# A change to a kernel

A Trainium2 kernel in raw Bass. Each change is traced through the code before it is run; then its result is given, and at the end why.

## The inputs

From the reference program:

~~~python
D_MODEL = 1024
BATCH = 1
SEQ = 1024
DEPTH = 1
GLA_HEADS = 4
GLA_DK = 64
GLA_DV = 128
GLA_QK_DIM = GLA_HEADS * GLA_DK
GLA_V_DIM = GLA_HEADS * GLA_DV
GATE_RANK = 16
GATE_NORMALIZER = 16.0
CHUNK = 64
CONV_DIM = 512
CONV_WIDTH = 3
IN_SPLITS = (GLA_QK_DIM, GLA_QK_DIM, GLA_V_DIM, GLA_V_DIM, GATE_RANK, CONV_DIM, CONV_DIM, CONV_DIM)
IN_DIM = sum(IN_SPLITS)
MIX_DIM = GLA_V_DIM + CONV_DIM
FFN_HIDDEN = int(math.ceil(8 * D_MODEL / 3 / 256) * 256)
PLE_DIM = 256
NORM_EPS = 1e-6
D_MIX = D_MODEL
HEAD_DIM = 64
W_A = D_MIX // 4
W_B = D_MIX // 4
W_C = D_MIX - W_A - W_B
N_HEADS_A = W_A // HEAD_DIM
N_Q_HEADS = W_C // HEAD_DIM
GQA_GROUP = 4
N_KV_HEADS = N_Q_HEADS // GQA_GROUP
KV_W = N_KV_HEADS * HEAD_DIM
CHUNK_2 = 128
CONV_WIDTH_2 = 31
CONV_PAD = CONV_WIDTH_2 // 2
WINDOW = 128
BLOCK = 128
N_BUCKETS = 32
MAX_DISTANCE = 128
LN_EPS = 1e-5
NEG_INF = -1e30
DEEPNORM_ALPHA = (2 * DEPTH) ** 0.25
DEEPNORM_BETA = (8 * DEPTH) ** -0.25
def setup_inputs(seed=0):
    out = dict(first_inputs(seed))
    for name, value in second_inputs(seed + 1).items():
        if name != "x":
            out[name + "_2"] = value
    return out
def setup_inputs(seed=0):
    import zlib
    import numpy as np
    out = dict(_drawn_inputs(seed))
    spreads = {}
    factors = {'b_gate': 3.565,
     'gn_g': 3.135,
     'ln3_g': 8.0,
     'ln_in_b_2': 2.77,
     'gmlp_ln_g_2': 8.0,
     'gmlp_ln_b_2': 51.005,
     'b_spatial_2': 6.169,
     'conv_b_2': 8.0,
     'conv_ln_g_2': 8.0,
     'conv_ln_b_2': 39.028,
     'attn_sink_2': 64.0,
     'rel_bias_2': 5.439,
     'post_ln_b_2': 2.737}
    for name, (base, spread) in spreads.items():
        noise = np.random.default_rng([zlib.crc32(name.encode()), seed]).standard_normal(out[name].shape)
        drawn = base * np.exp(spread * noise) if base else spread * noise
        out[name] = __import__('jax').numpy.asarray(drawn.astype(out[name].dtype))
    for name, factor in factors.items():
        out[name] = (out[name] * factor).astype(out[name].dtype)
    return out
~~~

## The kernel

This version passes the check below. Parts that the changes do not touch are left out, as marked.

~~~python
import math
from contextlib import ExitStack
import concourse.bass as bass
from concourse import mybir
import numpy as np
F32 = mybir.dt.float32
F32R = mybir.dt.float32r
I32 = mybir.dt.int32
ALU = mybir.AluOpType
ACT = mybir.ActivationFunctionType
AX_X = mybir.AxisListType.X
P = 128
T = 1024
HT = 512
D = 1024
KT = D // P
SLOT = KT * P
GLA_H, DK, DV = 4, 64, 128
QK_TILES = GLA_H * DK // P
NCH = T // P
LEVELS = 7
GROUPS1 = 3
RANK = 16
# ... lines 24 to 29 left out
HEADS2, HD = 8, 64
NBLK = T // P
NBUCKET, WINDOW = 32, 128
BAND = 3 * P
NEG = -1e30
# ... lines 35 to 42 left out
NVEC = VEC["one"] + 1
GLA_TICKS, ATT_TICKS = 42, 6
CONSTS = 9
S_GATE = 0
S_KQ = 1
# ... lines 48 to 52 left out
S_PLE = S_PROJ + 2
S_IN2 = S_PLE + 8
# ... lines 55 to 58 left out
C_PROJ = C_FFN + 12 * GROUPS
C_PLE = C_PROJ + 8
C_IN2 = C_PLE + 8
C_OUT2 = C_IN2 + 22
class Tick:
    def __init__(self, eng, sem):
        self.eng, self.sem, self.base, self.k, self.i, self.per = eng, sem, 0, 0, None, 0
    def enter(self, i, per, start=0):
        self.base, self.k, self.i, self.per, self.start = self.base + self.k - start * per, 0, i, per, start
    def leave(self, times):
        assert self.k == self.per, (self.k, self.per)
        self.base, self.k, self.i = self.base + self.per * (self.start + times), 0, None
# ... lines 71 to 79 left out
def build(nc, x_t, p_t, weights, vec, w_gate_up, consts, masks, onehot, window, rel_bias, w_sp, rows, b_sp, bias_scratch,
          out):
    with ExitStack() as ctx:
        def sem(name):
            return ctx.enter_context(nc.semaphore(name))
# ... lines 85 to 89 left out
        A_hi, A_lo = at("A_hi", 0, [P, KT, T], F32R), at("A_lo", 32, [P, KT, T], F32R)
        B_hi, B_lo = at("B_hi", 64, [P, KT, T], F32R), at("B_lo", 96, [P, KT, T], F32R)
# ... lines 92 to 94 left out
        R = at("R", 184, [P, T])
        sq = at("sq", 188, [P, 2, T])
        acc = at("acc", 196, [P, T])
        C0 = 200
        ident = at("ident", C0, [P, P])
        ones = at("ones", C0 + 0.5, [P, P])
        vecs = at("vecs", C0 + 1, [P, NVEC])
        tri = at("tri", C0 + 2, [P, P])
        wgu = at("wgu", C0 + 2.5, [RANK + 1, GLA_H * DK])
        lmask = at("lmask", C0 + 3.5, [P, LEVELS, P // 2], I32)
        dmask = at("dmask", C0 + 5.5, [P, P], I32)
        sgo = at("sgo", 128, [P, GLA_H, T])
        y = at("y", 144, [P, 4, T])
        qT, kT = at("qT", 64, [P, QK_TILES, T]), at("kT", 72, [P, QK_TILES, T])
        V = at("V", 80, [P, NCH, GLA_H * DV])
        bT = at("bT", 96, [P, QK_TILES, T])
        glT = at("glT", 104, [P, T])
# ... lines 112 to 115 left out
        E = at("E", 104, [P, LEVELS + 2, QK_TILES, P])
# ... lines 117 to 132 left out
        gs = at("gs", 112, [P, 2, T])
        acc2 = at("acc2", 120, [P, T])
# ... lines 135 to 150 left out
        bias = at("bias", 64, [P, HEADS2, BAND])
        sS = at("sS", 76, [P, 2, HEADS2, BAND])
        qs = at("qs", 100, [P, 2, 4, P])
        pT = at("pT", 104, [P, 2, 4, P])
        oN = at("oN", 108, [P, HEADS2 * HD])
        mx = at("mx", 110, [P, 2, HEADS2])
        nm = at("nm", 110.25, [P, 2, HEADS2])
        den = at("den", 110.5, [P, 2, HEADS2])
        es = at("es", 110.75, [P, 2, HEADS2])
        kw = at("kw", 112, [P, 2, BAND])
        oneh = at("oneh", 112, [NBUCKET, 512])
        relb = at("relb", 114, [NBUCKET, HEADS2])
        win = at("win", 115, [HEADS2, 512])
        fvec = at("fvec", 118, [HEADS2, 512])
        G = [ctx.enter_context(nc.psum_tensor(f"G{i}", [P, T], F32)) for i in range(2)]
        U = ctx.enter_context(nc.psum_tensor("U", [P, 4, HT], F32))
        U01 = U[:, 0:2, :].rearrange("p a n -> p (a n)")
        U23 = U[:, 2:4, :].rearrange("p a n -> p (a n)")
        S_bank = [U[:, 0, :], U[:, 1, :], G[1][:, 0:HT], G[1][:, HT:T]]
        vec_in, const_in, const2_in, bias_in, x_back, p_in, stored, fvec_out = map(
            sem, ("vec_in", "const_in", "const2_in", "bias_in", "x_back", "p_in", "stored", "fvec_out"))
        x_in = [sem(f"x_in{k}") for k in range(KT)]
        w_in = [sem(f"w_in{u}") for u in range(2)]
        w_hi_done, w_split, w_used = map(sem, ("w_hi_done", "w_split", "w_used"))
        acc_done = sem("acc_done")
        acc_free = [sem(f"acc_free{u}") for u in range(2)]
        op_hi, op_lo = sem("op_hi"), sem("op_lo")
# ... lines 178 to 184 stand in the diff
            sem, ("D_done", "E_done", "K_done", "kdt_done", "kdT_done", "lvl_done", "lvl_used"))
        o_done, kv_done, st_done, rt_done, on_done, ot_done, out_free, tap_done = map(
            sem, ("o_done", "kv_done", "st_done", "rt_done", "on_done", "ot_done", "out_free", "tap_done"))
        sa_done, hid_done, hid_hi, hid_lo, p_hi_done, p_lo_done, sg2_done, h_done = map(
            sem, ("sa_done", "hid_done", "hid_hi", "hid_lo", "p_hi_done", "p_lo_done", "sg2_done", "h_done"))
        part_done, mean_done, d_done, cen_done, var_done, n_done, x2_done = map(
            sem, ("part_done", "mean_done", "d_done", "cen_done", "var_done", "n_done", "x2_done"))
        yb_done, avt_done, avtok_done, bag_done, vrt_done, vn_done, mixa_done, ua_done, cvt_done, Vt_done = map(
            sem, ("yb_done", "avt_done", "avtok_done", "bag_done", "vrt_done", "vn_done", "mixa_done", "ua_done",
                  "cvt_done", "Vt_done"))
        csum_done, cstat, cmean, cd_done, csq, crt, cn_done, csilu, cs_done = map(
            sem, ("csum_done", "cstat", "cmean", "cd_done", "csq", "crt", "cn_done", "csilu", "cs_done"))
        qs_done, s_done, sb_done, nm_done, p_done, es_done, pt_done, pT_done, pv_done, oN_done, oT_done, yc_done = map(
            sem, ("qs_done", "s_done", "sb_done", "nm_done", "p_done", "es_done", "pt_done", "pT_done", "pv_done",
                  "oN_done", "oT_done", "yc_done"))
        fin_done = sem("fin_done")
        def tile(t, j):
            return t[:, bass.ds(j, 1), :].rearrange("p a n -> p (a n)")
        def levels(grp):
            return range(3 * grp, min(3 * grp + 3, LEVELS + 1))
        def col(name, j=0):
            return vecs[:, bass.ds(VEC[name] + j, 1)]
        def f(ap):
            return ap.bitcast(F32)
        bias_view = bass.AP(bias_scratch.tensor, P - 1, [[512 - 1, P], [P * 512, HEADS2], [1, BAND]])
        block = ctx.enter_context(nc.Block())
        @block.sync
# ... lines 212 to 221 stand in the diff
                    load(u, 2 * i + 2 + u)
            sp.wait_ge(w_split, SLOTS - 2)
            load(0, SLOTS - 1)
            for k in range(KT):
                sp.wait_ge(fin_done, k + 1)
                sp.dma_start(out[:, k * T:(k + 1) * T], h[:, k, :]).then_inc(stored, 16)
            sp.wait_ge(stored, 16 * KT)
        @block.gpsimd
        def _(pool):
            def split(u, s, first):
                pool.wait_ge(w_in[u], s * 8 + (16 if u == 0 else 8))
                if not first:
                    pool.wait_ge(w_used, s - 1)
                pool.nop(nofuse=True)
                pool.tensor_scalar(w_hi[:, u, :], raw[:, u, :], 1.0, None, ALU.mult).then_inc(w_hi_done, 1)
                pool.wait_ge(w_hi_done, s + 1)
                pool.tensor_tensor(w_lo[:, u, :], raw[:, u, :], f(w_hi[:, u, :]), ALU.subtract).then_inc(w_split, 1)
            split(0, 0, True)
            split(1, 1, True)
            with pool.Fori(0, (S_IN2 - 1) // 2) as i:
                for u in range(2):
                    split(u, 2 * i + 2 + u, False)
            def subtract_mean(n, m):
                pool.wait_ge(mean_done, n)
                for k in range(KT // 2, KT):
                    pool.tensor_tensor(h[:, k, :], h[:, k, :], m[:, :], ALU.subtract).then_inc(cen_done, 1)
# ... lines 248 to 254 left out
        def _(pe):
            def three(u, c, n, g, hi, lo, k, start, stop, first=False, last=None):
                wh, wl = w_hi[:, u, c * P:(c + 1) * P], w_lo[:, u, c * P:(c + 1) * P]
                for w, x, s0, s1 in ((wh, hi, start, False), (wh, lo, False, False), (wl, hi, False, stop)):
                    for b in range(2):
                        mm = pe.matmul(G[g][:, b * HT:(b + 1) * HT], w, x[:, k, b * HT:(b + 1) * HT], start=s0, stop=s1)
                        if first:
                            mm.then_inc(w_used, 1)
                            first = False
                if last is not None:
                    mm.then_inc(last, 1)
            def gemm(u, s, a, g, hi, lo, op=None, free=True, before=None):
                pe.wait_ge(w_split, s + 1)
                if free:
                    pe.wait_ge(acc_free[g], a)
                for k in range(KT):
                    if before is not None and k == 5:
                        before()
                    if op is not None:
                        pe.wait_ge(op_lo, op + k + 1)
                    three(u, k, KT, g, hi, lo, k, k == 0, k == KT - 1,
                          first=(k == 0 and not (isinstance(s, int) and s == 0)),
                          last=acc_done if k == KT - 1 else None)
            def gemm4(u, s, a, g, hi, lo, k0):
                pe.wait_ge(w_split, s + 1)
                for b in range(4):
                    gg = (g + b) % 2
                    pe.wait_ge(acc_free[gg], a + (g + b) // 2)
# ... lines 283 to 303 stand in the diff
            mm.then_inc(logit_done, 1)
            def turn_v(j):
                pe.wait_ge(acc_free[1], j + S_VG // 2 + 1)
                for c in range(NCH):
                    mm = pe.transpose(U01[:, c * P:(c + 1) * P], vT[:, c * P:(c + 1) * P], ident[:, :])
                mm.then_inc(vtr_done, 1)
            gemm(0, S_VG + 1, 3, 0, A_hi, A_lo)
            pe.wait_ge(la_done, 1)
            for j in range(QK_TILES):
                for c in range(NCH):
                    mm = pe.matmul(U[:, 2 * j + c // 4, c % 4 * P:(c % 4 + 1) * P], la[:, c, j * P:(j + 1) * P], tri[:, :],
                                   start=True, stop=True)
            mm.then_inc(cum_done, 1)
            pe.wait_ge(out_free, 1)
            turn_v(0)
            with pe.Fori(1, GLA_H) as j:
                gemm(1, 2 * j + S_VG, j + 2, 1, A_hi, A_lo)
                gemm(0, 2 * j + S_VG + 1, j + 3, 0, A_hi, A_lo)
                pe.wait_ge(V_done, j)
                turn_v(j)
            with pe.Fori(0, 2) as i:
                tiles_done = 0
                def project(count):
                    nonlocal tiles_done
                    for n, k in (divmod(x, KT) for x in range(tiles_done, tiles_done + count)):
                        u = (n + 1) % 2
                        if k == 0:
                            pe.wait_ge(w_split, 6 * i + S_CONV + n + 1)
                            pe.wait_ge(acc_free[u], 3 * i + (S_CONV + n) // 2)
                        three(u, k, KT, u, A_hi, A_lo, k, k == 0, k == KT - 1, first=(k == 0), last=acc_done if k == KT - 1 else None)
                    tiles_done += count
                def scores(m, grp):
# ... lines 336 to 339 left out
                    if grp == GROUPS1 - 1:
                        pe.wait_ge(st_done, c + 1)
                        for j in range(QK_TILES):
                            mm = pe.transpose(U[:, 3, j * P:(j + 1) * P], E[:, LEVELS, j, :], ident[:, :])
                        mm.then_inc(kdt_done, 1)
                    pe.wait_ge(lvl_used, GROUPS1 * c + grp + 1)
                    for l in levels(grp):
                        n = P // 2 if l < LEVELS else P
                        for hd in range(GLA_H):
# ... lines 349 to 352 left out
                            mm = pe.matmul(U[:, hd % 2, at_col:at_col + n], keys, qry, start=True, stop=True)
                    mm.then_inc(lvl_done, 1)
                def outputs(m):
# ... lines 356 to 359 left out
                    for j in range(QK_TILES):
                        pe.matmul(U[:, 2, j * 2 * DV:(j + 1) * 2 * DV], qh[:, m % 2, j, :], state[:, j, :],
                                  start=True, stop=False)
                        for r in range(2):
                            hd = 2 * j + r
                            vv = V[:, bass.ds(c, 1), hd * DV:(hd + 1) * DV].rearrange("p a n -> p (a n)")
                            mm = pe.matmul(U[:, 2, hd * DV:(hd + 1) * DV], Ssb[:, m % 2, r, j, :], vv, start=False, stop=(r == 1))
                    mm.then_inc(o_done, 1)
                    for j in range(QK_TILES):
                        vv = V[:, bass.ds(c, 1), j * 2 * DV:(j + 1) * 2 * DV].rearrange("p a n -> p (a n)")
                        mm = pe.matmul(U[:, 3, j * 2 * DV:(j + 1) * 2 * DV], kdT[:, j, :], vv, start=True, stop=True)
                    mm.then_inc(kv_done, 1)
                def turn_o(m):
                    pe.wait_ge(on_done, 4 * i + m + 1)
                    for hd in range(GLA_H):
                        mm = pe.transpose(U[:, 2, hd * P:(hd + 1) * P], on[:, hd, :], ident[:, :])
                    mm.then_inc(ot_done, 1)
# ... lines 377 to 383 left out
            pe.wait_ge(w_split, S_OUT + 1)
            pe.wait_ge(acc_free[1], S_OUT // 2)
            order = [4, 5, 6, 7, 0, 1, 2, 3]
            for n, k in enumerate(order):
                pe.wait_ge(op_lo, KT + n + 1)
                three(1, k, KT, 1, B_hi, B_lo, k, n == 0, n == KT - 1, first=(n == 0),
                      last=acc_done if n == KT - 1 else None)
            gemm(0, S_OUT + 1, (S_OUT + 1) // 2, 0, B_hi, B_lo)
            with pe.Fori(1, 4) as i:
                gemm(1, 2 * i + S_OUT, i + S_OUT // 2, 1, B_hi, B_lo)
                gemm(0, 2 * i + S_OUT + 1, i + (S_OUT + 1) // 2, 0, B_hi, B_lo)
            def up(s, a, first=False):
                for n in range(4):
                    u = (n + 1) % 2
                    gemm(u, s + n, a + (n + 1) // 2, u, A_hi, A_lo, op=2 * KT if first and n == 0 else None)
                    if first and n == 0:
                        pe.wait_ge(sum_done, 2 * KT)
                        sums(U01, acc)
            def down(s, a, n, buf):
                pe.wait_ge(hid_lo, n)
                gemm4(1, s, a, 1, B_hi, B_lo, 2 * buf)
                gemm4(0, s + 1, a + 2, 1, B_hi, B_lo, 2 * buf)
            up(S_FFN, C_FFN // 2, first=True)
            with pe.Fori(0, (GROUPS - 1) // 2) as i:
                s, a = 12 * i + S_FFN + 4, 12 * i + (C_FFN + 4) // 2
                up(s, a)
                down(s + 4, a + 2, 4 * i + 2, 0)
                up(s + 6, a + 6)
                down(s + 10, a + 8, 4 * i + 4, 1)
            down(S_PROJ - 2, (C_PROJ - 8) // 2, 2 * GROUPS, 0)
            pe.wait_ge(p_lo_done, 2)
            gemm4(1, S_PROJ, C_PROJ // 2, 1, p_hi, p_lo, 0)
            gemm4(0, S_PROJ + 1, C_PROJ // 2 + 2, 1, p_hi, p_lo, 0)
            gemm(1, S_PLE, C_PLE // 2, 1, A_hi, A_lo, op=3 * KT)
# ... lines 418 to 426 stand in the diff
            gemm(1, S_PLE + 2, C_PLE // 2 + 1, 1, A_hi, A_lo, before=lambda: part_sum(1, acc2))
            gemm(0, S_PLE + 3, C_PLE // 2 + 2, 0, A_hi, A_lo)
# ... lines 429 to 441 stand in the diff
                for n in ns:
                    pe.wait_ge(acc_free[(n + 1) % 2], (C_IN2 + n) // 2 + 1)
            projected(6, 7)
            for j in range(2):
                for c in range(NBLK):
                    mm = pe.transpose((U01, U23)[j][:, c * P:(c + 1) * P], avT[:, j, c * P:(c + 1) * P], ident[:, :])
            mm.then_inc(avt_done, 1)
            pair(S_IN2 + 12, a2 + 6)
            pe.wait_ge(csum_done, 1)
            pe.wait_ge(avtok_done, 2)
            sums(U01, t1, cstat)
            with pe.Fori(7, 9) as i:
                pair(2 * i + S_IN2, i + a2)
            pe.wait_ge(csum_done, 2)
            sums(U23, t1, cstat)
            with pe.Fori(9, 11) as i:
                pair(2 * i + S_IN2, i + a2)
# ... lines 459 to 462 left out
            for c in range(NBLK):
                mm = pe.transpose(U01[:, c * P:(c + 1) * P], cvT[:, c * P:(c + 1) * P], ident[:, :])
            mm.then_inc(cvt_done, 1)
            for j in range(2):
                if j == 0:
                    dst = U23
                else:
                    dst = U01
                    pe.wait_ge(Vt_done, 1)
                for c in range(NBLK):
                    for r in range(2):
                        hd = 2 * j + r
                        mm = pe.matmul(dst[64 * r:64 * r + 64, c * P:(c + 1) * P], vn[:, c, hd * HD:(hd + 1) * HD],
                                       wsp[:, hd, :], start=True, stop=True)
                mm.then_inc(mixa_done, 1)
# ... lines 478 to 486 left out
            def weigh(n, par, nkb, kb0):
                def values(hd):
                    pe.wait_ge(pT_done, n * HEADS2 + hd + 1)
# ... lines 490 to 492 left out
                    for kb in range(nkb):
                        vv = Vt[:, bass.ds(kb0 + kb, 1), (hd // 4) * HD:(hd // 4) * HD + HD].rearrange("p a n -> p (a n)")
                        mm = pe.matmul(U[:, 2 + par, c0:c0 + HD], pT[:, hd % 2, kb, :], vv, start=(kb == 0), stop=(kb == nkb - 1))
                    mm.then_inc(pv_done, 1)
                for hd in range(HEADS2):
# ... lines 498 to 501 left out
                    for kb in range(nkb):
                        mm = pe.transpose(G[0][:, hd % 2 * HT + kb * P:hd % 2 * HT + (kb + 1) * P],
                                          sS[:, par, hd, kb * P:(kb + 1) * P], ident[:, :])
                    mm.then_inc(pt_done, 1)
# ... lines 506 to 508 left out
            def turn_att(n, par):
                pe.wait_ge(oN_done, n + 1)
                for j in range(4):
                    mm = pe.transpose(U[:, 2 + par, j * P:(j + 1) * P], oN[:, j * P:(j + 1) * P], ident[:, :])
                mm.then_inc(oT_done, 1)
# ... lines 514 to 520 left out
            with pe.Fori(0, 2) as i:
                n = 2 * i + 1
                qk(n + 1, 0, BAND), turn_att(n - 1, 0), weigh(n, 1, 3, n - 1)
                qk(n + 2, 1, BAND), turn_att(n, 1), weigh(n + 1, 0, 3, n)
            qk(6, 0, BAND), turn_att(4, 0), weigh(5, 1, 3, 4)
            qk(7, 1, 2 * P), turn_att(5, 1), weigh(6, 0, 3, 5)
            turn_att(6, 0), weigh(7, 1, 2, 6)
            turn_att(7, 1)
            gemm(1, S_OUT2, C_OUT2 // 2, 1, B_hi, B_lo, op=5 * KT)
            gemm(0, S_OUT2 + 1, C_OUT2 // 2 + 1, 0, B_hi, B_lo)
            gemm(1, S_OUT2 + 2, C_OUT2 // 2 + 1, 1, B_hi, B_lo, before=lambda: part_sum(KT + 1, acc3))
            gemm(0, S_OUT2 + 3, C_OUT2 // 2 + 2, 0, B_hi, B_lo)
            with pe.Fori(2, 4) as i:
                gemm(1, 2 * i + S_OUT2, i + C_OUT2 // 2, 1, B_hi, B_lo)
                gemm(0, 2 * i + S_OUT2 + 1, i + C_OUT2 // 2 + 1, 0, B_hi, B_lo)
            part_sum(2 * KT, acc3)
            square_sum(6 * KT)
# ... lines 538 to 551 stand in the diff
                act.activation(sq[:, u, :], src, ACT.Square).then_inc(sq_done, 1)
            act.wait_ge(vec_in, 16)
# ... lines 554 to 566 stand in the diff
            act.wait_ge(logit_done, 1)
            tick(act.activation(sp_flat, logits, ACT.Abs))
            tick.wait()
            tick(act.activation(sp_flat, sp_flat, ACT.Exp, scale=-1.0))
            tick.wait()
            act.activation(sp_flat, sp_flat, ACT.Ln, bias=col("one")).then_inc(sp_done, 1)
            def gate_silu(j):
                act.wait_ge(acc_free[0], j + (S_VG + 1) // 2 + 1)
                act.nop(nofuse=True)
                act.activation(tile(sgo, j), gt[:, :], ACT.Silu).then_inc(sg_done, 1)
            def values(j):
                act.wait_ge(vtr_done, j + 1)
                act.nop(nofuse=True)
                act.activation(V[:, :, bass.ds(j * DV, DV)], U01.rearrange("p (c n) -> p c n", c=NCH), ACT.Copy).then_inc(V_done, 1)
            gate_silu(0)
            act.wait_ge(cum_done, 1)
            act.activation(bT[:, :, :].rearrange("p a n -> p (a n)"), logits, ACT.Copy).then_inc(out_free, 1)
            values(0)
            with act.Fori(1, GLA_H) as j:
                gate_silu(j)
                values(j)
            with act.Fori(0, 2) as i:
                tick.enter(i, 4 * 5)
# ... lines 590 to 599 left out
                def turned(m):
                    act.wait_ge(kdt_done, 4 * i + m + 1)
                    act.activation(kdT[:, :, :].rearrange("p j n -> p (j n)"), U[:, 3, 0:QK_TILES * P], ACT.Copy).then_inc(kdT_done, 1)
# ... lines 603 to 609 left out
                def first_tap(jj):
                    n = 3 * jj + 1
                    act.wait_ge(acc_free[(n + 1) % 2], 3 * i + (S_CONV + n) // 2 + 1)
                    act.nop(nofuse=True)
                    act.activation(tile(y, 2 * i + jj), cu[:, :], ACT.Copy, scale=col("conv", 2 * i + jj + 2 * 4)).then_inc(tap_done, 1)
# ... lines 615 to 621 left out
            act.wait_ge(acc_free[0], (C_OUT - 1) // 2 + 1)
            for k in (4, 5, 6, 7, 0, 1, 2, 3):
                src = y[:, k - 4, :] if k >= 4 else sgo[:, k, :]
                act.activation(B_hi[:, k, :], src, ACT.Copy).then_inc(op_hi, 1)
# ... lines 626 to 671 left out
            E3 = 3 * KT
# ... lines 673 to 750 left out
            def turned_w(n, nkb):
                for hd in range(HEADS2):
# ... lines 753 to 756 left out
                    act.activation(pT[:, hd % 2, 0:nkb, :].rearrange("p k n -> p (k n)"),
                                   G[0][:, hd % 2 * HT:hd % 2 * HT + nkb * P], ACT.Copy).then_inc(pT_done, 1)
# ... lines 759 to 766 left out
            for k in range(KT):
                src = ua[:, k, :] if k < 2 else co[:, k - 2, :] if k < 4 else cg[:, k - 4, :]
                act.activation(B_hi[:, k, :], src, ACT.Copy).then_inc(op_hi, 1)
            token_mean(7, mean2, 2 * P)
            for k in range(2):
                act.wait_ge(d_done, KT + k + 1)
                squares(h[:, k, :], k, 5 * KT + k - 1)
            with act.Fori(1, 4) as i:
                for u in range(2):
                    act.wait_ge(d_done, 2 * i + KT + u + 1)
# ... lines 777 to 779 left out
            act.activation(R[:, :], R[:, :], ACT.Sqrt, bias=col("ln_eps")).then_inc(root_done, 1)
            with act.Fori(0, KT) as k:
# ... lines 782 to 785 left out
        def _(dve):
            tick = Tick(dve, dve_tick)
            def read_out(a, g, dst, by=None):
                dve.wait_ge(acc_done, a + 1)
                dve.tensor_tensor(dst, G[g][:, :], R[:, :] if by is None else by, ALU.mult).then_inc(acc_free[g], 1)
            def inverse(n, dst=R):
                dve.wait_ge(root_done, n)
                dve.reciprocal(dst[:, :], dst[:, :]).then_inc(norm_done, 1)
            def clear(t):
                tick(dve.memset(t, 0.0))
                tick.wait()
            def add_square(u, e, e_sq):
                dve.wait_ge(sq_done, e_sq + 1)
                dve.wait_ge(sum_done, e)
                dve.tensor_tensor(acc[:, :], acc[:, :], sq[:, u, :], ALU.add).then_inc(sum_done, 1)
            def low(dst_hi, dst_lo, k_hi, k_lo, src, n, gain=None, done=None):
                dve.wait_ge(op_hi, n + 1)
                if gain is None:
                    ins = dve.tensor_tensor(tile(dst_lo, k_lo), src, f(tile(dst_hi, k_hi)), ALU.subtract)
# ... lines 805 to 826 stand in the diff
                dve.scalar_tensor_tensor(qT[:, j, :], G[s % 2][:, :], DK ** -0.5, R[:, :], ALU.mult, ALU.mult).then_inc(acc_free[s % 2], 1)
            dve.wait_ge(sp_done, 1)
            dve.scalar_tensor_tensor(la[:, :, :].rearrange("p a n -> p (a n)"), U[:, :, :].rearrange("p a n -> p (a n)"), 0.0,
                                     sp_t[:, :, :].rearrange("p a n -> p (a n)"), ALU.min, ALU.subtract).then_inc(la_done, 1)
            read_out(S_VG, 1, vT[:, :])
            read_out(S_VG + 1, 0, gt[:, :])
            with dve.Fori(1, GLA_H) as j:
                dve.wait_ge(vtr_done, j)
                read_out(2 * j + S_VG, 1, vT[:, :])
                dve.wait_ge(sg_done, j)
                read_out(2 * j + S_VG + 1, 0, gt[:, :])
            dve.wait_ge(sg_done, GLA_H)
            dve.wait_ge(vtr_done, GLA_H)
            dve.wait_ge(out_free, 1)
            tick(dve.tensor_tensor(R2[:, :], R[:, :], R[:, :], ALU.mult))
            dve.memset(Ssb[:, :, :, :, :], 0.0).then_inc(lvl_used, 1)
            dve.memset(state[:, :, :], 0.0).then_inc(st_done, 1)
            with dve.Fori(0, 2) as i:
                tick.enter(i, GLA_TICKS)
# ... lines 846 to 849 left out
                def differences(m):
                    c = 4 * i + m
                    b = chunk(bT, c)
                    for l in range(LEVELS):
# ... lines 854 to 858 left out
                    last = b[:, :, P - 1:P].broadcast_to([P, QK_TILES, P])
                    dve.tensor_tensor(E[:, LEVELS, :, :], last, b, ALU.subtract).then_inc(D_done, 1)
                def decayed(m, grp):
                    if grp == 0:
                        dve.wait_ge(E_done, 4 * i + m + 1)
                    for l in levels(grp):
                        if l < LEVELS:
                            hw = 64 >> l
                            dst = qt[:, l, :, :].rearrange("p j (b n) -> p j b n", n=hw)
# ... lines 868 to 876 left out
                    dve.tensor_tensor(ek, ek, kk, ALU.mult).then_inc(K_done, 1)
                def collect(m, grp):
# ... lines 879 to 881 left out
                    for l in levels(grp):
                        n = P // 2 if l < LEVELS else P
                        src = U[:, 0:2, l % 3 * P:l % 3 * P + QK_TILES * n]
                        if l < LEVELS:
                            hw = 64 >> l
                            dst = Ssb[:, m % 2, :, :, :].rearrange("p r j (b two n) -> p r j b two n", two=2, n=hw)[:, :, :, :, 1, :]
                            src = src.rearrange("p r (j b n) -> p r j b n", j=QK_TILES, n=hw)
                            mask = lmask[:, l, :].rearrange("p (b n) -> p b n", n=hw).unsqueeze(1).unsqueeze(1)
                            mask = mask.broadcast_to([P, 2, QK_TILES, 64 // hw, hw])
                        else:
                            dst, src = Ssb[:, m % 2, :, :, :], src.rearrange("p r (j n) -> p r j n", j=QK_TILES)
# ... lines 893 to 937 left out
                def conv_out(jj):
# ... lines 939 to 941 left out
                    dve.tensor_tensor(yj, yj, G[1 - n % 2][:, :], ALU.mult).then_inc(acc_free[1 - n % 2], 1)
# ... lines 943 to 954 left out
            dve.wait_ge(acc_free[0], (C_OUT - 1) // 2 + 1)
# ... lines 956 to 959 left out
            with dve.Fori(0, 4) as i:
                for u in range(2):
                    k = 2 * i + u
                    dve.wait_ge(acc_done, C_OUT + k + 1)
                    dve.tensor_tensor(tile(h, k), G[1 - u][:, :], tile(h, k), ALU.add).then_inc(acc_free[1 - u], 1)
                    dve.wait_ge(acc_free[1 - u], i + (C_OUT + u) // 2 + 1)
# ... lines 966 to 969 left out
            def up(n, a, half, buf):
                for kk in range(2):
# ... lines 972 to 974 left out
                    dve.wait_ge(acc_free[0], half + kk + 2)
                    dve.tensor_tensor(ft[:, kk, 1, :], ft[:, kk, 1, :], ft[:, kk, 0, :], ALU.mult).then_inc(hid_done, 1)
                    dve.wait_ge(hid_hi, n + kk + 1)
                    dve.tensor_tensor(B_lo[:, 2 * buf + kk, :], ft[:, kk, 1, :], f(B_hi[:, 2 * buf + kk, :]), ALU.subtract).then_inc(hid_lo, 1)
            def down(a):
                for ob in range(KT):
                    dve.wait_ge(acc_done, a + ob + 1)
                    dve.tensor_tensor(h[:, ob, :], h[:, ob, :], G[1 - ob % 2][:, :], ALU.add).then_inc(acc_free[1 - ob % 2], 1)
            up(0, C_FFN, C_FFN // 2, 0)
            for k in range(2):
                dve.wait_ge(p_hi_done, k + 1)
                dve.tensor_tensor(p_lo[:, k, :], p_raw[:, k, :], f(p_hi[:, k, :]), ALU.subtract).then_inc(p_lo_done, 1)
            with dve.Fori(0, (GROUPS - 1) // 2) as i:
                a, half = 24 * i + C_FFN + 4, 12 * i + (C_FFN + 4) // 2
                up(4 * i + 2, a, half, 1)
                down(a + 4)
                up(4 * i + 4, a + 12, half + 6, 0)
                down(a + 16)
            clear(acc[:, :])
            def last_down(k, i, u):
                dve.wait_ge(acc_done, C_PROJ - 8 + k + 1)
                dve.tensor_tensor(tile(h, k), G[1 - u][:, :], tile(h, k), ALU.add).then_inc(acc_free[1 - u], 1)
            last_down(0, 0, 0), last_down(1, 0, 1), add_square(0, 2 * KT, 2 * KT)
            with dve.Fori(1, 4) as i:
                last_down(2 * i, i, 0), add_square(1, 2 * KT + 2 * i - 1, 2 * KT + 2 * i - 1)
                last_down(2 * i + 1, i, 1), add_square(0, 2 * KT + 2 * i, 2 * KT + 2 * i)
# ... lines 1001 to 1008 stand in the diff
                dve.tensor_tensor(tile(h, k), tile(h, k), gs[:, u, :], ALU.add).then_inc(h_done, 1)
                dve.wait_ge(h_done, k + 1)
            def add_scaled_square(u, e):
                dve.wait_ge(sq_done, e + 1)
                dve.wait_ge(sum_done, e)
                dve.scalar_tensor_tensor(acc[:, :], sq[:, u, :], LN_EPS, acc[:, :], ALU.mult, ALU.add).then_inc(sum_done, 1)
            def centre(k):
                dve.scalar_tensor_tensor(tile(h, k), tile(h, k), col("lnf", k), mean[:, :], ALU.mult, ALU.subtract).then_inc(d_done, 1)
            def unshift(total, shift):
                dve.scalar_tensor_tensor(total[:, :], shift[:, :], -2.0, total[:, :], ALU.mult, ALU.add).then_inc(part_done, 1)
            def factor(n_mean, n_stat, n_root, m):
                dve.wait_ge(mean_done, n_mean)
                tick(dve.tensor_tensor(sq[:, 0, :], m[:, :], m[:, :], ALU.mult))
# ... lines 1022 to 1031 stand in the diff
            inverse(3)
# ... lines 1033 to 1039 stand in the diff
                else:
                    dve.scalar_tensor_tensor(acc2[:, :], h[:, 1, :], col("lnf", 1), acc2[:, :], ALU.mult, ALU.add).then_inc(part_done, 1)
                add_scaled_square(k, E3 + k)
            dve.wait_ge(mean_done, 1)
            for k in range(2):
                centre(k)
# ... lines 1046 to 1064 stand in the diff
                dve.tensor_tensor(tile(h, k), tile(h, k), R[:, :], ALU.mult).then_inc(n_done, 1)
            def low2(k):
                low(B_hi, B_lo, k, k, tile(h, k), 4 * KT + k)
            scaled(0), scaled(1)
            with dve.Fori(0, 2) as k:
                scaled(k + 2), low2(k)
            dve.wait_ge(cen_done, KT // 2)
            with dve.Fori(2, KT - 2) as k:
                scaled(k + 2), low2(k)
            low2(KT - 2), low2(KT - 1)
            def projected(n):
                dve.wait_ge(acc_free[(n + 1) % 2], (C_IN2 + n) // 2 + 1)
            for j in range(2):
                projected(2 * j), projected(2 * j + 1)
                dve.tensor_tensor(yb[:, j, :], yb[:, j, :], t1[:, :], ALU.mult).then_inc(yb_done, 1)
            dve.wait_ge(yb_done, 2)
            mid = TAPS2 // 2
            for tap in [mid] + [t for t in range(TAPS2) if t != mid]:
                last = tick.now()
                for j in range(2):
                    w, o = col("conv2", tap * 2 + j), tap - mid
                    if o == 0:
                        tick(dve.tensor_scalar(co[:, j, :], yb[:, j, :], w, col("conv2_b", j), ALU.mult, ALU.add))
                        continue
                    lo, hi = max(0, -o), T - max(0, o)
                    tick.wait(last - 1 + j)
                    tick(dve.scalar_tensor_tensor(co[:, j, lo:hi], yb[:, j, lo + o:hi + o], w, co[:, j, lo:hi], ALU.mult, ALU.add))
# ... lines 1092 to 1096 left out
            dve.tensor_tensor(t1[:, :], co[:, 0, :], co[:, 1, :], ALU.add).then_inc(csum_done, 1)
# ... lines 1098 to 1114 left out
            dve.tensor_tensor(vn[:, :, :], vn[:, :, :], shift, ALU.add).then_inc(vn_done, 1)
            dve.wait_ge(cmean, 1)
            for j in range(2):
                dve.tensor_tensor(co[:, j, :], co[:, j, :], t1[:, :], ALU.subtract).then_inc(cd_done, 1)
            dve.wait_ge(csq, 2)
            dve.tensor_tensor(t1[:, :], t1[:, :], t2[:, :], ALU.add).then_inc(csum_done, 1)
# ... lines 1121 to 1186 left out
            for k in range(KT):
                src = ua[:, k, :] if k < 2 else co[:, k - 2, :] if k < 4 else cg[:, k - 4, :]
# ... lines 1189 to 1224 left out
def kernel(**inputs):
# ... lines 1226 to 1269 left out
    vec = np.concatenate([
# ... lines 1271 to 1277 left out
    consts = np.concatenate([np.eye(P, dtype=f32), np.ones((P, P), f32),
                             np.triu(np.ones((P, P), f32)) / f32.type(16)], axis=1)
    masks = []
# ... lines 1281 to 1284 left out
    masks = np.concatenate(masks + [np.eye(P, dtype=bool)], axis=1).astype(np.int32)
# ... lines 1286 to 1291 left out
    onehot = (np.arange(NBUCKET)[:, None] == bucket[None]).astype(f32)
    window = np.broadcast_to(np.where(dist <= WINDOW, 0.0, NEG).astype(f32), (HEADS2, 512))
# ... lines 1294 to 1306 left out
    scratch = nc.dram_tensor("bias_scratch", [HEADS2, P, 512], F32, kind="Internal").ap()
# ... lines 1308 to 1312 left out
~~~

## The check

Each version is built for the chip and then run in the instruction-level simulator with its race detector on. The run must end, and the outputs must be finite and agree with the reference within bounds. A version can fail by a data race, a semaphore race, a deadlock, NaN or inf, wrong values, a read of memory that it has not written, or a refusal by the build. The simulator fills memory that was never written with NaN and refuses most reads of bytes that still belong to an earlier tile. The race detector takes semaphore waits and drains, with what follows from them, as order. Queue order serves between TensorE's matmuls and transposes, except in the row-tile case below; on another engine it does not order a compute instruction's write after an earlier compute instruction's read, whatever the distance. It also counts as data races, when nothing orders them, two engines on one PSUM bank and 32-partition quadrant, reads included; two matmuls from different row tiles of one tiling mode into one bank and quadrant; and two Pool instructions in which different Q7 cores both read or both write the same 16 partitions, the cores being counted from each operand's start partition. A wait on an engine's compute instruction covers its earlier compute instructions. Most reads of SBUF or PSUM bytes last written under another tensor's name are refused, padding included.

## Change 1, to the kernel above

~~~diff
--- before.py
+++ after.py
@@ -178,7 +178,7 @@
         sq_done, sum_done = sem("sq_done"), sem("sum_done")
         stat_done, root_done, norm_done = map(sem, ("stat_done", "root_done", "norm_done"))
         act_tick, dve_tick = sem("act_tick"), sem("dve_tick")
-        f_done, fv_done = sem("f_done"), sem("fv_done")
+        f_done, fv_done, ones_done, low_done = map(sem, ("f_done", "fv_done", "ones_done", "low_done"))
         logit_done, sp_done, la_done, cum_done, vtr_done, V_done, sg_done = map(
             sem, ("logit_done", "sp_done", "la_done", "cum_done", "vtr_done", "V_done", "sg_done"))
         D_done, E_done, K_done, kdt_done, kdT_done, lvl_done, lvl_used = map(
@@ -212,10 +212,19 @@
         def _(sp):
             def load(u, s):
                 sp.dma_start(raw[:, u, :], weights[bass.ds(s, 1)].rearrange("a p n -> (a p) n")).then_inc(w_in[u], 16)
+            sp.dma_start(vecs[:, :], vec).then_inc(vec_in, 16)
+            load(0, 0)
             for k in range(KT):
                 sp.dma_start(h[:, k, :], x_t[:, k * T:(k + 1) * T]).then_inc(x_in[k], 16)
-                if k in (1, 3):
-                    load(k // 2, k // 2)
+                if k == 3:
+                    load(1, 1)
+            small = [(ones, consts[:, P:2 * P]), (oneh, onehot), (relb, rel_bias), (win, window), (ident, consts[:, 0:P]),
+                     (tri, consts[:, 2 * P:3 * P]), (wgu, w_gate_up)]
+            for dst, src in small:
+                sp.dma_start(dst[:, :], src).then_inc(const_in, 16)
+            sp.dma_start(lmask[:, :, :], masks[:, 0:LEVELS * P // 2].rearrange("p (l n) -> p l n", l=LEVELS)).then_inc(const_in, 16)
+            sp.dma_start(dmask[:, :], masks[:, LEVELS * P // 2:]).then_inc(const_in, 16)
+            assert len(small) + 2 == CONSTS
             with sp.Fori(0, (SLOTS - 3) // 2) as i:
                 for u in range(2):
                     sp.wait_ge(w_split, 2 * i + u + 1)
@@ -283,21 +292,24 @@
                     for k in range(2):
                         three(u, 2 * b + k, 2, gg, hi, lo, k0 + k, k == 0, k == 1, first=(b == 0 and k == 0),
                               last=acc_done if k == 1 else None)
-            def sums(dst, src, what=stat_done):
+            def sums(dst, src, what=stat_done, used=False):
                 for b in range(2):
                     mm = pe.matmul(dst[:, b * HT:(b + 1) * HT], ones[:, :], src[:, b * HT:(b + 1) * HT],
                                    start=True, stop=True)
+                    if used and b == 0:
+                        mm.then_inc(w_used, 1)
                 mm.then_inc(what, 1)
             gemm(0, 0, None, 0, A_hi, A_lo, op=0, free=False)
-            pe.wait_ge(const_in, 16 * CONSTS)
-            pe.matmul(U[0:HEADS2, 2, :], relb[:, :], oneh[:, :], start=True, stop=True).then_inc(f_done, 1)
-            pe.wait_ge(sum_done, KT)
-            sums(U01, acc)
-            gemm(1, S_KQ, None, 1, A_hi, A_lo, free=False)
+            def first_sums():
+                pe.wait_ge(const_in, 16 * CONSTS)
+                pe.matmul(U[0:HEADS2, 2, :], relb[:, :], oneh[:, :], start=True, stop=True).then_inc(f_done, 1)
+                pe.wait_ge(sum_done, KT)
+                sums(U01, acc)
+            gemm(1, S_KQ, None, 1, A_hi, A_lo, free=False, before=first_sums)
             with pe.Fori(0, 2) as i:
                 gemm(0, 2 * i + S_KQ + 1, i + 1, 0, A_hi, A_lo)
                 gemm(1, 2 * i + S_KQ + 2, i + 1, 1, A_hi, A_lo)
-            pe.wait_ge(acc_free[0], 1)
+            pe.wait_ge(low_done, 1)
             for c in range(NCH):
                 mm = pe.matmul(U[:, c // 2, c % 2 * 256:c % 2 * 256 + 256], glT[0:RANK + 1, c * P:(c + 1) * P], wgu[:, :],
                                start=True, stop=True)
@@ -418,9 +430,9 @@
             pe.wait_ge(sum_done, 3 * KT)
             sums(U01, acc)
             gemm(0, S_PLE + 1, C_PLE // 2 + 1, 0, A_hi, A_lo)
-            def part_sum(n, src):
+            def part_sum(n, src, used=False):
                 pe.wait_ge(part_done, n)
-                sums(U01, src)
+                sums(U01, src, used=used)
             def square_sum(e):
                 pe.wait_ge(sum_done, e)
                 sums(U23, acc)
@@ -429,13 +441,20 @@
             with pe.Fori(2, 4) as i:
                 gemm(1, 2 * i + S_PLE, i + C_PLE // 2, 1, A_hi, A_lo)
                 gemm(0, 2 * i + S_PLE + 1, i + C_PLE // 2 + 1, 0, A_hi, A_lo)
-            part_sum(KT, acc2)
+            part_sum(KT, acc2, used=True)
             square_sum(5 * KT)
             def pair(s, a, op=None):
                 gemm(1, s, a, 1, B_hi, B_lo, op=op)
                 gemm(0, s + 1, a + 1, 0, B_hi, B_lo)
             a2 = C_IN2 // 2
-            pair(S_IN2, a2, op=4 * KT)
+            for k in range(KT):
+                for u in (1, 0):
+                    if k == 0:
+                        pe.wait_ge(w_split, S_IN2 + 2 - u)
+                        pe.wait_ge(acc_free[u], a2 + 1 - u)
+                    pe.wait_ge(op_lo, 4 * KT + k + 1)
+                    three(u, k, KT, u, B_hi, B_lo, k, k == 0, k == KT - 1, first=(k == KT - 1 and u == 0),
+                          last=acc_done if k == KT - 1 else None)
             with pe.Fori(1, 6) as i:
                 pair(2 * i + S_IN2, i + a2)
             def projected(*ns):
@@ -538,14 +557,6 @@
         @block.scalar
         def _(act):
             tick = Tick(act, act_tick)
-            act.dma_start(vecs[:, :], vec).then_inc(vec_in, 16)
-            small = [(ident, consts[:, 0:P]), (ones, consts[:, P:2 * P]), (tri, consts[:, 2 * P:3 * P]),
-                     (oneh, onehot), (relb, rel_bias), (win, window), (wgu, w_gate_up)]
-            for dst, src in small:
-                act.dma_start(dst[:, :], src).then_inc(const_in, 16)
-            act.dma_start(lmask[:, :, :], masks[:, 0:LEVELS * P // 2].rearrange("p (l n) -> p l n", l=LEVELS)).then_inc(const_in, 16)
-            act.dma_start(dmask[:, :], masks[:, LEVELS * P // 2:]).then_inc(const_in, 16)
-            assert len(small) + 2 == CONSTS
             def squares(src, u, last_wait):
                 act.wait_ge(sum_done, last_wait)
                 act.nop(nofuse=True)
@@ -554,13 +565,19 @@
             for k in range(KT):
                 act.wait_ge(x_in[k], 16)
                 act.activation(A_hi[:, k, :], h[:, k, :], ACT.Copy, scale=col("ln1", k)).then_inc(op_hi, 1)
+            for k in range(KT):
                 squares(h[:, k, :], k % 2, max(k - 1, 0))
-            act.wait_ge(fv_done, 1)
-            act.dma_start(bias_scratch, fvec[:, :].unsqueeze(1).broadcast_to([HEADS2, P, 512])).then_inc(fvec_out, 16)
+            act.wait_ge(ones_done, 1)
+            act.wait_ge(acc_done, 1)
+            act.activation(glT[0:RANK, :], G[0][0:RANK, :], ACT.Copy).then_inc(acc_free[0], 1)
             def root(n, src, scale, eps, dst=R, at_stat=None):
                 act.wait_ge(stat_done, at_stat)
                 act.activation(dst[:, :], src, ACT.Sqrt, bias=col(eps), scale=scale).then_inc(root_done, 1)
             root(1, U01, 1.0 / D, "eps", at_stat=1)
+            act.wait_ge(acc_done, 2)
+            act.activation(kT[:, 0, :], G[1][:, :], ACT.Copy).then_inc(acc_free[1], 1)
+            act.wait_ge(fv_done, 1)
+            act.dma_start(bias_scratch, fvec[:, :].unsqueeze(1).broadcast_to([HEADS2, P, 512])).then_inc(fvec_out, 16)
             act.wait_ge(fvec_out, 16)
             logits = U[:, :, :].rearrange("p a n -> p (a n)")
             sp_flat = sp_t[:, :, :].rearrange("p a n -> p (a n)")
@@ -805,22 +822,24 @@
                 else:
                     ins = dve.scalar_tensor_tensor(tile(dst_lo, k_lo), src, gain, f(tile(dst_hi, k_hi)), ALU.mult, ALU.subtract)
                 ins.then_inc(op_lo, 1)
+            dve.memset(glT[0:RANK + 1, :], 1.0).then_inc(ones_done, 1)
             clear(acc[:, :])
             dve.wait_ge(vec_in, 16)
             for k in range(KT):
                 low(A_hi, A_lo, k, k, h[:, k, :], k, col("ln1", k))
+            for k in range(KT):
                 add_square(k % 2, k, k)
-            tick(dve.memset(glT[0:RANK + 1, :], 1.0))
             dve.wait_ge(const_in, 16 * CONSTS)
             dve.wait_ge(f_done, 1)
             dve.tensor_tensor(fvec[:, :], U[0:HEADS2, 2, :], win[:, :], ALU.add).then_inc(fv_done, 1)
             inverse(1)
             tick.wait()
             dve.wait_ge(norm_done, 1)
-            dve.wait_ge(acc_done, 1)
-            dve.tensor_tensor(glT[0:RANK, :], G[0][0:RANK, :], R[0:RANK, :], ALU.mult).then_inc(acc_free[0], 1)
-            for j in range(QK_TILES):
-                read_out(S_KQ + j, (S_KQ + j) % 2, kT[:, j, :])
+            dve.wait_ge(acc_free[0], 1)
+            dve.tensor_tensor(glT[0:RANK, :], glT[0:RANK, :], R[0:RANK, :], ALU.mult).then_inc(low_done, 1)
+            dve.wait_ge(acc_free[1], 1)
+            tick(dve.tensor_tensor(kT[:, 0, :], kT[:, 0, :], R[:, :], ALU.mult))
+            read_out(S_KQ + 1, 0, kT[:, 1, :])
             for j in range(QK_TILES):
                 s = S_KQ + QK_TILES + j
                 dve.wait_ge(acc_done, s + 1)
@@ -1001,8 +1020,7 @@
             add_square(1, 3 * KT - 1, 3 * KT - 1)
             with dve.Fori(0, KT) as k:
                 low(A_hi, A_lo, k, k, tile(h, k), 3 * KT + k, col("ln3", k))
-            def gated_in(k, i, u):
-                read_out(C_PLE + k, 1 - u, gs[:, u, :])
+            def gate_in(k, i, u):
                 dve.wait_ge(sg2_done, k + 1)
                 tick(dve.tensor_tensor(gs[:, u, :], gs[:, u, :], tile(pj[u], i), ALU.mult))
                 tick.wait()
@@ -1022,10 +1040,9 @@
                 dve.wait_ge(stat_done, n_stat)
                 tick.wait()
                 dve.scalar_tensor_tensor(R[:, :], U23, 1.0 / D, sq[:, 0, :], ALU.mult, ALU.subtract).then_inc(var_done, 1)
-                for k in range(2):
-                    tick(dve.tensor_tensor(h[:, k, :], h[:, k, :], m[:, :], ALU.subtract))
+                tick(dve.tensor_tensor(h[:, 0, :], h[:, 0, :], m[:, :], ALU.subtract))
                 inverse(n_root)
-                for k in range(2, KT // 2):
+                for k in range(1, KT // 2):
                     tick(dve.tensor_tensor(h[:, k, :], h[:, k, :], m[:, :], ALU.subtract))
                 tick.wait()
             E3 = 3 * KT
@@ -1033,7 +1050,8 @@
             clear(acc[:, :])
             dve.wait_ge(norm_done, 3)
             for k in range(2):
-                gated_in(k, 0, k)
+                read_out(C_PLE + k, 1 - k, gs[:, k, :])
+                gate_in(k, 0, k)
                 if k == 0:
                     tick(dve.tensor_scalar(acc2[:, :], h[:, 0, :], col("lnf", 0), None, ALU.mult))
                     tick.wait()
@@ -1046,19 +1064,26 @@
             unshift(acc2, mean)
             for k in range(2):
                 add_square(k, E3 + 2 + k, E3 + 2 + k)
-            with dve.Fori(1, 4) as i:
-                tick.enter(i, 2, start=1)
+            def taken_in(k, e):
+                dve.wait_ge(d_done, k + 1)
+                dve.wait_ge(part_done, k)
+                dve.tensor_tensor(acc2[:, :], acc2[:, :], tile(h, k), ALU.add).then_inc(part_done, 1)
+                add_square(1, e + 1, e + 1)
+            def next_tile(k, i, u, e, before):
+                read_out(C_PLE + k, 1 - u, gs[:, u, :])
+                if before:
+                    taken_in(k - 1, e - 2)
+                gate_in(k, i, u)
+                dve.wait_ge(sq_done, e + 1)
+                centre(k)
+                add_scaled_square(0, e)
+            next_tile(2, 1, 0, E3 + 4, False), next_tile(3, 1, 1, E3 + 6, True)
+            with dve.Fori(2, 4) as i:
+                tick.enter(i, 2, start=2)
                 for u in range(2):
-                    k, e = 2 * i + u, 4 * i + 2 * u + E3
-                    gated_in(k, i, u)
-                    dve.wait_ge(sq_done, e + 1)
-                    centre(k)
-                    add_scaled_square(0, e)
-                    dve.wait_ge(d_done, k + 1)
-                    dve.wait_ge(part_done, k)
-                    dve.tensor_tensor(acc2[:, :], acc2[:, :], tile(h, k), ALU.add).then_inc(part_done, 1)
-                    add_square(1, e + 1, e + 1)
-                tick.leave(3)
+                    next_tile(2 * i + u, i, u, 4 * i + 2 * u + E3, True)
+                tick.leave(2)
+            taken_in(KT - 1, E3 + 2 * KT - 2)
             factor(2, 6, 4, mean)
             dve.wait_ge(norm_done, 4)
             def scaled(k):
~~~

### Trace

1. The hunks in order.
 - Semaphores: `ones_done` and `low_done` are added.
 - Sync: it now issues `vecs`, slot 0, the x tiles with slot 1 after k=3, then nine constant DMAs on `const_in`.
 - PE start: `sums` gains `used`. The bias matmul (U bank 2) and the first sums (U01) move to k==5 of slot 1. The gate logits wait on `low_done`.
 - PE, PLE and IN2: `part_sum(KT, acc2, used=True)` increments `w_used`. Slots S_IN2 and S_IN2+1 are interleaved over G[1] and G[0].
 - ACT: its constant DMAs are removed, all A_hi copies precede all squares, and it evacuates G[0][0:16] to glT and G[1] to kT[0].
 - DVE start: the memset moves to the front, the lows precede the adds, and glT and kT[0] are scaled in place.
 - DVE PLE: `gated_in` is split, the acc2 and square additions run one tile late, and the tick loop starts at 2. `factor` moves one subtraction behind `inverse`.

2. Sync. `small` has 7 entries plus lmask and dmask, which is 9 = CONSTS, so `const_in` reaches 144 and PE and DVE wait for exactly that full count. The DMA part of the Trainium skill says only the full count proves landing. `load(0, 0)` and `load(1, 1)` each give their `w_in[u]` 16. Pool waits for 0*8+16 = 16 and 1*8+8 = 16. ACT and DVE both still execute `wait_ge(vec_in, 16)` before `col(...)`. No wait precedes these DMAs on sync, so nothing can hold them back.

3. First phase, ACT against DVE. ACT produces op_hi 1..8, then squares k=0 and k=1 with wait 0, k=2 with `sum_done` ≥ 1, and k=7 with ≥ 6. DVE does eight lows needing op_hi 1..8, then `add_square(k % 2, k, k)` needing sq_done k+1 and sum_done k. Does the sq buffer get overwritten early? Square 2 writes sq[0] after sum_done 1, which is the add of square 0. Square 7 writes sq[1] after sum_done 6, the add of square 5. Both are ordered. acc is cleared with `tick.wait()` inside `clear`, before the first add.

4. PE slots 0 and 1. Slot 0 waits op_lo 1..8, which needs no square. Slot 1 reads the same A tiles. At k=5, `first_sums` waits const_in 144, then sum_done 8. ACT's first wait on PE, `act.wait_ge(acc_done, 1)`, follows its eight squares, and slot 0 finishes without them, so there is no cycle. The inserted matmuls write U banks 0, 1 and 2, while the open group is in G[1]. The PSUM part of the skill confines `first_mm` to the bank written, so G[1]'s partial sum survives.

5. New ACT reads of PSUM. `activation(glT[0:RANK, :], G[0][0:RANK, :])` follows acc_done ≥ 1, and PE writes G[0] again only in slot 2, after `acc_free[0]` ≥ 1. `activation(kT[:, 0, :], G[1])` follows acc_done ≥ 2, and slot 3 waits `acc_free[1]` ≥ 1. Meanwhile DVE reads U[0:8, 2] and ACT's root reads U01, which are different banks. In that window PE writes U01 up to `stat_done`, then G[1] to the end of slot 1, then G[0]. No bank is shared. Operands start at partition 0 and are fp32, so they are legal.

6. Can two increments meet one wait on `acc_free`? ACT now gives number 1 on both. DVE's number 2 on `acc_free[0]` is `read_out(S_KQ + 1, 0, ...)`, after `dve.wait_ge(acc_free[0], 1)`. Its number 2 on `acc_free[1]` is the q evacuation of slot 3, after `dve.wait_ge(acc_free[1], 1)`. The order ACT then DVE is forced, and totals are unchanged. Slot 2 waits 1, slot 3 waits 1, slot 4 waits 2 (slot 2 read) and slot 5 waits 2 (slot 3 read). These are the right reads.

7. glT bytes. The DVE memset writes rows 0..16 and increments ones_done. ACT waits for it and overwrites rows 0..15. DVE waits acc_free[0] ≥ 1, then multiplies in place by R after norm_done 1, and increments low_done. PE's logits wait low_done, covering row 16 as well. They overwrite U bank 2, last read by fvec's add, an earlier DVE instruction covered by low_done. They also overwrite U01, read by ACT's Sqrt, which precedes root_done, which `inverse(1)` awaited. wgu was covered by const_in in `first_sums`.

8. kT[0]. ACT's write at 72 KiB lands before any printed use of that region. DVE's in-place multiply waits acc_free[1] ≥ 1 and is followed only by a tick. Is there a later reader without order? The next use of kT[0] is ACT's, in the chunk loop, after `vtr_done` ≥ 4. Those transposes wait for acc_free[1] increments made by later DVE read-outs, so the multiply is covered. The removed tick on the memset is replaced by this one, leaving the count at two.

9. Circularity through the bias table. ACT waits stat_done 1, acc_done 2, then fv_done. DVE's fvec add needs f_done, given at slot 1's k=5, and runs before `inverse(1)`. ACT's root does not wait for fv_done. The chain runs forward only. sp_flat is still written only after fvec_out 16.

10. `w_used`. Slot s adds one at its first matmul except slot 0, so it equals S_IN2-1 after slot S_IN2-1 starts. `part_sum(KT, acc2, used=True)` raises it to S_IN2. This permits split(S_IN2+1) into buffer 0, whose previous user S_IN2-1 was issued wholly before the sums. The TensorE part of the skill says matmuls complete in program order. Next, `first=(k == KT - 1 and u == 0)` gives S_IN2+1, permitting split(S_IN2+2) into buffer 1. The order (1, 0) puts slot S_IN2's last matmul before that one. Slot S_IN2+2's first matmul then gives S_IN2+2, as before.

11. Does the interleave deadlock? At k=0, u=0, PE waits w_split S_IN2+2. Pool's first loop ends at slot S_IN2, since S_IN2 is odd. The following Pool order is partly left out. If `subtract_mean` comes first, its mean_done depends on `part_sum`, already issued on PE. If the split comes first, it needs w_used S_IN2, also already supplied. Either order proceeds. The acc_free waits are a2 for u=1 and a2+1 for u=0. Slot S_IN2+1 previously waited the same a2+1, satisfied by PLE column 7's reader. Had slot S_IN2 waited on its own pair, this would hang; it does not, because C_IN2 is odd and the even columns below it number a2+1. acc_done increments keep the order G[1], G[0], and op_lo waits run from 4*KT+1 to 4*KT+8.

12. PLE on DVE. After `unshift`, part_done is 2, and after two adds sum_done is E3+4. k=2: e=E3+4, scaled add gives sum_done E3+5. k=3: read-out, then `taken_in(2, E3+4)` waits part_done 2 and makes it 3, and its add needs sq_done E3+6 and gives E3+6. Then gate and e=E3+6 give E3+7. k=4 (i=2, u=0): e=8+E3, and `taken_in(3, E3+6)` makes part_done 4. k=7: e=E3+14, taken_in(6, E3+12). The tail `taken_in(7, E3+14)` yields part_done 8 and sum_done E3+16 = 5*KT, what PE awaits.

13. Could ACT's left-out order stall? The DVE order of increments on sum_done, d_done, part_done and h_done is the same. Only `read_out(k)` moved, and it moved earlier than taken_in(k-1), which cannot starve a waiter. PE's gemm for column k does not depend on the delayed additions. gs[u] was last read by the h addition of tile k-2, whose h_done was awaited in `gate_in`, so the earlier write is ordered. acc2 is delayed but h[k-1] stays centred until `factor`. mean is rewritten only after part_done 8, later than centre(7).

14. Ticks. Tiles 2 and 3 add two outside the loop. `enter(i, 2, start=2)` subtracts 4, and iteration 2 adds 2*2, restoring it. Each trip ticks twice, one per gate. `leave(2)` adds 2*(2+2), so the net is 4 for two trips. The assert k == per holds. `factor` still has five ticks, with a final `tick.wait()` covering h[0..3] before `scaled`. R is produced by `inverse` and awaited by norm_done 4.

15. Weighing. Every moved wait has a replacement, counts agree, and no bank is shared. The riskiest new access is ACT's evacuation of G[0] and G[1] with shared acc_free counters, closed by `dve.wait_ge(acc_free[0], 1)` and `dve.wait_ge(acc_free[1], 1)`. The second riskiest is the w_used shift, closed by the (1, 0) order. The left-out ACT and Pool lines keep a small doubt. The forecast is a pass.

Verdict before the run: it passes the check (chance of passing: 90 in 100).

### Result

The version passed the check.

## Why change 1 passed

A near version failed with a data race:

~~~text
RaceCondition: Single-core race (core 0)
WRITE(w_hi_55) without proper synchronization with prior op READ(w_hi_55) which is PE instruction #5685, but this WRITE is only synchronized with PE instructions through #5676.
Prior Instruction I-3139 :  PE Matmult out=[dt.float32@G1_set+512:[[1024, 128], [1, 512]]] in=[dt.float32r@B_lo_52_set+1536:[[8192, 128], [1, 512]], dt.float32r@w_hi_55_set+1152:[[2048, 128], [1, 128]]] start_tensor_calc=False stop_tensor_calc=False tile_size=(128, 128) tile_position=(0, 0) 
[cut]
~~~

From that version to this one:

~~~diff
--- before.py
+++ after.py
@@ -454,5 +454,5 @@
                         pe.wait_ge(acc_free[u], a2 + 1 - u)
                     pe.wait_ge(op_lo, 4 * KT + k + 1)
-                    three(u, k, KT, u, B_hi, B_lo, k, k == 0, k == KT - 1, first=(k == 0 and u == 0),
+                    three(u, k, KT, u, B_hi, B_lo, k, k == 0, k == KT - 1, first=(k == KT - 1 and u == 0),
                           last=acc_done if k == KT - 1 else None)
             with pe.Fori(1, 6) as i:
~~~

The place most easily broken is the reuse of weight buffer 1 when slots S_IN2 and S_IN2+1 are interleaved. Pool's `split` of slot S_IN2+2 overwrites `w_hi[:, 1, :]` after `pool.wait_ge(w_used, s - 1)`, that is w_used ≥ S_IN2+1. Slot S_IN2 reads that buffer in all eight k steps, so the increment must come after its last read. `first=(k == KT - 1 and u == 0)` with the order `(1, 0)` puts it there. Matmuls complete in program order, by the Trainium skill's TensorE page.

The near version used `first=(k == 0 and u == 0)`, so the increment came while slot S_IN2 still had k = 1 to 7 to read. Its message names a `w_hi` read at +1152 = 1024 + 128 (buffer 1, block 1), with B_lo at +1536 = 1024 + 512 and output in G1: the slot with u = 1, at k = 1. From the incrementing matmul, five remain in its group and the named read is the fourth of the next, giving 9 = 5685 - 5676.

The other increment, S_IN2, comes from `part_sum(KT, acc2, used=True)`, which releases buffer 0 after slot S_IN2-1's matmuls. The deciding rule, that a reused buffer's write must wait for its last read, is in the check and the message.

On a chip. No chip run of this version is shown, and a pass in the simulator leaves that open.

The trace in hindsight. The forecast was right. Step 10 decided it: it counted w_used to S_IN2 through the sums and to S_IN2+1 through "The order (1, 0) puts slot S_IN2's last matmul before that one", the very point the near version's race confirms. The recounts of `sum_done` (E3+16 = 5*KT), `part_done` (8), ticks (net 4) and `acc_free` (slots 2 and 3 wait 1, slots 4 and 5 wait 2) agree with the code. Step 11 left Pool's order of `subtract_mean` against the next split open and argued both ways; step 13 rested on left-out ACT lines. The pass settles in the simulator that neither stalls.

To carry over. When two weight slots are interleaved on TensorE, place each buffer-release increment after the last read of the buffer that the waiting split will overwrite, and count which slot's wait each increment meets.
